# A change to a kernel

A Trainium2 kernel in raw Bass. Each change is traced through the code before it is run; then its result is given, and at the end why.

## The inputs

From the reference program:

~~~python
D_MODEL = 1024
BATCH = 1
SEQ = 512
DEPTH = 1
DEC_BATCH = 1
DEC_SEQ = 256
PAST_LEN = 128
HEAD_DIM = 64
A_Q_HEADS = 8
A_KV_HEADS = 2
A_GROUP = A_Q_HEADS // A_KV_HEADS
B_WINDOWS = (128, 512, 2048)
B_DILATIONS = (1, 4, 16)
B_N_GROUPS = len(B_WINDOWS)
B_HEADS_PER_GROUP = 4
B_HEADS = B_N_GROUPS * B_HEADS_PER_GROUP
D_FF = 4 * D_MODEL
GRID_W = 64
AXIAL_THETA = 10000.0
PARTIAL_THETA = 500000.0
PARTIAL_ROPE_DIM = HEAD_DIM // 4
Q_BLOCK = 128
EPS = 1e-6
A_Q_W = A_Q_HEADS * HEAD_DIM
A_KV_W = A_KV_HEADS * HEAD_DIM
B_W = B_HEADS * HEAD_DIM
B_OUT_W = B_HEADS_PER_GROUP * HEAD_DIM
IN_SPLITS = (A_Q_W, A_KV_W, A_KV_W, B_W, B_W, B_W, D_MODEL, D_MODEL)
IN_W = sum(IN_SPLITS)
kernel_name = "hybrid_axial_gqa_dilated_encoder"
_drawn_inputs = setup_inputs
def setup_inputs(seed: int = 0) -> dict:
    key = jax.random.key(seed)
    ks = jax.random.split(key, 13)
    f32 = jnp.float32
    def w(k, shape, fan_in):
        return jax.random.normal(k, shape, f32) * (fan_in ** -0.5)
    def gain(k, shape):
        return 1.0 + 0.02 * jax.random.normal(k, shape, f32)
    return {
        "x_prompt": jax.random.normal(ks[0], (BATCH, SEQ, D_MODEL), f32),
        "x_sample": jax.random.normal(ks[1], (DEC_BATCH, DEC_SEQ, D_MODEL), f32),
        "w_in": w(ks[2], (DEPTH, D_MODEL, IN_W), D_MODEL),
        "w_a_out": w(ks[3], (DEPTH, A_Q_W, D_MODEL), A_Q_W),
        "w_b_out": w(ks[4], (DEPTH, B_OUT_W, D_MODEL), B_OUT_W),
        "w_out": w(ks[5], (DEPTH, D_MODEL, D_MODEL), D_MODEL),
        "g_mix": gain(ks[6], (DEPTH, D_MODEL)),
        "q_gain": gain(ks[7], (DEPTH, HEAD_DIM)),
        "k_gain": gain(ks[8], (DEPTH, HEAD_DIM)),
        "g_mlp": gain(ks[9], (DEPTH, D_MODEL)),
        "w_up": w(ks[10], (DEPTH, D_MODEL, D_FF), D_MODEL),
        "w_down": w(ks[11], (DEPTH, D_FF, D_MODEL), D_FF),
        "g_final": gain(ks[12], (D_MODEL,)),
    }
def setup_inputs(seed=0):
    import zlib
    import numpy as np
    out = dict(_drawn_inputs(seed))
    spreads = {}
    factors = {'g_mix': 8.0, 'q_gain': 8.0, 'k_gain': 8.0, 'g_mlp': 9.121, 'g_final': 8.251}
    for name, (base, spread) in spreads.items():
        noise = np.random.default_rng([zlib.crc32(name.encode()), seed]).standard_normal(out[name].shape)
        drawn = base * np.exp(spread * noise) if base else spread * noise
        out[name] = __import__('jax').numpy.asarray(drawn.astype(out[name].dtype))
    for name, factor in factors.items():
        out[name] = (out[name] * factor).astype(out[name].dtype)
    return out
~~~

## The kernel

This version passes the check below. Parts that the changes do not touch are left out, as marked.

~~~python
from contextlib import ExitStack
import numpy as np
import concourse.bass as bass
from concourse import mybir
F32 = mybir.dt.float32
F32R = mybir.dt.float32r
ALU = mybir.AluOpType
ACT = mybir.ActivationFunctionType
AX_X = mybir.AxisListType.X
P = 128
D = 1024
KC = D // P
TILES, PROMPT_TILES = 6, 4
TOK = TILES * P
PROMPT, SAMPLE = 512, 256
HALF = TOK // 2
HD = 64
A_HEADS, A_KV, A_GROUP = 8, 2, 4
B_HEADS, B_GROUPS = 4, 3
FF = 4096
COLS = 512
EPS = 1e-6
SCALE = HD ** -0.5
RING = 16
MLP_STEPS = FF // COLS
# ... lines 26 to 31 stand in the diff
STAT_B = TILES * B_HEADS
STATS = STAT_A + B_GROUPS * STAT_B
def weight_blocks():
    def full(name, matrix, col, rows):
        return (name, [[(matrix, k * P, col, COLS, 0, 0, P)] for k in range(rows // P)])
    def head_pairs(name, matrix, col):
        return (name, [[(matrix, (x * A_GROUP + g) * HD, col, COLS, 0, x * HD, HD) for x in range(A_KV)]
                       for g in range(A_GROUP)])
# ... lines 40 to 46 stand in the diff
    gate_b = [full(f"gb{j}", "w_in", G_B + j * COLS, D) for j in range(2)]
# ... lines 48 to 53 left out
    branch_a, band, classes = [], [], []
# ... lines 55 to 69 left out
def make_schedule():
    blocks = weight_blocks()
    sizes = {name: len(chunks) for name, chunks in blocks}
    owner = [name for name, chunks in blocks for _ in chunks]
    branch_a, band, classes = attention_units()
    steps, units, finished, turned, fresh = [], [], set(), set(), []
    state = {"cut": 0, "tick": 0}
# ... lines 77 to 82 left out
    def unit(name, i, count, rate=0, cut=2, between=None):
        need = len(owner) - owner[::-1].index(name)
        cuts(max(0, need - state["cut"]))
        assert state["cut"] >= need
        for j in range(rate - 1):
            steps.append(("part", name, i, sizes[name] * j // rate, sizes[name] * (j + 1) // rate))
            (between or attend)()
        steps.append(("unit", name, i))
        cuts(cut)
        if i == count - 1:
            finished.add(name)
# ... lines 94 to 100 stand in the diff
            return classes.pop(0)
# ... lines 102 to 112 left out
    def attend(count=1):
        for _ in range(count):
# ... lines 115 to 134 left out
            if 0 <= i - 2 < len(units):
# ... lines 136 to 143 stand in the diff
    waiting = []
    def turn_next():
        b, t = waiting.pop(0)
        steps.append(("turn_qk", b, t))
        fresh.append([(b, t), 0])
    def rotated_unit(name, t, rate=0):
        unit(name, t, TILES, rate)
        waiting.append((name, t))
        while len(waiting) > 2:
            turn_next()
# ... lines 154 to 183 stand in the diff
                unit(name, t, TILES, rate)
                if waiting:
# ... lines 186 to 239 left out
class Plan:
    def __init__(self):
        self.blocks, self.units, self.steps = make_schedule()
        self.chunks = [c for _, chunks in self.blocks for c in chunks]
        self.start, self.index, self.size = {}, {}, {}
        n = 0
        for b, (name, chunks) in enumerate(self.blocks):
            self.start[name], self.index[name], self.size[name] = n, b, len(chunks)
            n += len(chunks)
# ... lines 249 to 258 stand in the diff
                self.turn_no[s] = len(self.turn_no)
# ... lines 260 to 263 left out
        self.landed, self.landed_total = [], [0] * RING
# ... lines 265 to 269 left out
    for u, (branch, _, _) in enumerate(units):
# ... lines 271 to 275 left out
def build(nc, x_prompt, x_sample, w_in, w_a_out, w_b_out, w_out, g_mix, q_gain, k_gain, g_mlp, w_up,
          w_down, g_final, rope_a_tab, rope_b_tab, mask_tab, ident_tab, x_turned, g_turned, y_prompt, y_sample):
    plan = Plan()
    blocks, units, steps = plan.blocks, plan.units, plan.steps
    matrices = {"w_in": w_in[0], "w_a_out": w_a_out[0], "w_b_out": w_b_out[0], "w_out": w_out[0]}
# ... lines 281 to 287 left out
    with ExitStack() as ctx:
        def sb(stack, name, shape, dt=F32):
            return stack.enter_context(nc.sbuf_tensor(name, shape, dt))
        def sem(name):
            return ctx.enter_context(nc.semaphore(name))
        st = ExitStack()
        ring_whole = sb(st, "ring_whole", [P, RING, COLS])
# ... lines 295 to 299 left out
        ident = sb(ctx, "ident", [P, P])
        band_mask = sb(ctx, "band_mask", [P, 3 * P])
        class_mask = sb(ctx, "class_mask", [P, 3, 8])
        rope_qc = sb(ctx, "rope_qc", [P, PROMPT_TILES, HD])
        rope_qs = sb(ctx, "rope_qs", [P, PROMPT_TILES, HD])
        rope_kc = sb(ctx, "rope_kc", [P, PROMPT_TILES, HD])
        rope_ks = sb(ctx, "rope_ks", [P, PROMPT_TILES, HD])
        rope_b = sb(ctx, "rope_b", [P, 10, 2, 16])
# ... lines 308 to 312 left out
        x_eps = sb(ctx, "x_eps", [P, TILES])
        x_rms = sb(ctx, "x_rms", [P, TILES])
        x_rms_c = sb(ctx, "x_rms_c", [P, TILES])
        x_rms_row = sb(ctx, "x_rms_row", [P, TOK])
# ... lines 317 to 326 stand in the diff
        xT = sb(st, "xT", [P, KC, TOK])
        st.close()
        st = ExitStack()
        q_tok = sb(st, "q_tok", [P, TILES, A_HEADS * HD])
        k_hi = sb(st, "k_hi", [P, TOK], F32R)
# ... lines 332 to 341 stand in the diff
        st.close()
        st = ExitStack()
        sb(st, "hold_r", [P, 24576 // 4])
        rope_raw = sb(st, "rope_raw", [P, 2, PROMPT_TILES, HD])
# ... lines 346 to 353 stand in the diff
        o_b = sb(st, "o_b", [P, B_GROUPS, TILES, GW])
        st.close()
        st = ExitStack()
        sb(st, "hold_o", [P, (21504 + 12288) // 4])
        oTa_hi = sb(st, "oTa_hi", [P, 4, TOK], F32R)
# ... lines 359 to 365 stand in the diff
# ... lines 366 to 371 left out
        st = ExitStack()
# ... lines 373 to 392 left out
        def banks(name):
            return [ctx.enter_context(nc.psum_tensor(f"{name}{i}", [P, 512], F32)) for i in range(2)]
        unit_ps, score_ps, turn_ps, out_ps = banks("unit_ps"), banks("score_ps"), banks("turn_ps"), banks("out_ps")
        landed = [sem(f"landed{i}") for i in range(RING)]
        x_landed = [sem(f"x_landed{i}") for i in range(TILES)]
        ident_in = sem("ident_in")
# ... lines 399 to 405 left out
# ... lines 406 to 413 stand in the diff
# ... lines 414 to 419 left out
        unit_done = sem("unit_done")
        unit_free = [sem(f"unit_free{i}") for i in range(2)]
# ... lines 422 to 434 stand in the diff
# ... lines 435 to 464 left out
        def free_of(sems, n):
            return sems[n % 2], n // 2 + 1
# ... lines 467 to 469 left out
        def tokens_of(name, t):
            if name in ("v12", "qk1", "qk2"):
                return slice(t, PROMPT, 4) if t < PROMPT_TILES else slice(PROMPT + t - 4, TOK, 2)
# ... lines 473 to 479 stand in the diff
        def class_order(branch, t):
            return (int(branch) - 1) * TILES + t
# ... lines 482 to 488 stand in the diff
# ... lines 489 to 493 left out
        def _(sp):
# ... lines 495 to 501 stand in the diff
                        sp.dma_start(ring_whole[part:part + rows, n % RING, at:at + width],
                                     matrices[matrix][row:row + rows, col:col + width]).then_inc(landed[n % RING], 16)
# ... lines 504 to 562 left out
        def _(pe):
# ... lines 564 to 570 left out
            def unit(name, i, end):
                n = plan.unit_no[("unit", name, i)]
                begin = begun.get(n, 0)
                begun[n] = end
                if begin == 0:
                    wait_bank(pe, unit_free, n)
# ... lines 577 to 584 stand in the diff
                    for c in range(2):
                        pe.wait_ge(*free_of(turn_free, plan.turn_no[("turn_b", 1, c)]))
                for k in range(begin, end):
                    if i == 0:
                        pe.wait_ge(lo_cut, first_chunk + k + 1)
                    if name == "wo0" and i == 0:
                        pe.wait_ge(*((mix_ready_0, k + 1) if k < 4 else (mix_ready_1, k - 3)))
                    slot = (first_chunk + k) % RING
                    if token_major:
                        cols = tokens_of(name, i)
                        last = split_product(out[:, :], (act_hi[:, k, cols], act_lo[:, k, cols]), ring(slot),
                                             k == 0, k == size - 1)
                    else:
                        c, h = i // 2, i % 2
                        hi, lo = {"g": (act_hi, act_lo), "a": (oTa_hi, oTa_lo),
                                  "b": (oTb_hi, oTb_lo)}[name[0] if name[0] == "g" else name[1]]
                        cols = slice(h * HALF, (h + 1) * HALF)
# ... lines 602 to 608 stand in the diff
                    if p == 2:
                        pe.wait_ge(lo_cut, k + 1)
                    for t in range(TILES):
                        if p < 2 and t % 3 == 0:
                            pe.wait_ge((x_hi, x_lo)[p], 2 * k + t // 3 + 1)
# ... lines 614 to 627 stand in the diff
                for tt in {seg[1] + seg[2] - 1 for seg in segs}:
                    pe.wait_ge(*free_of(turn_free, plan.turn_no[("turn_qk", "kva", tt)]))
# ... lines 630 to 662 left out
            def turn_p(u):
# ... lines 664 to 669 left out
# ... lines 670 to 676 stand in the diff
                if branch == "A" and u % 2 == 0:
                    return
                pe.wait_ge(*free_of(turn_free, plan.turn_no[("turn_p", u)]))
                bank = out_ps[group[u] % 2]
# ... lines 681 to 726 left out
            for s in steps:
                kind = s[0]
                if kind == "unit":
# ... lines 730 to 740 stand in the diff
                                            ident[:, :])
# ... lines 742 to 749 stand in the diff
                        last = pe.matmul(turn_ps[n % 2][:, c * P:(c + 1) * P], x_rms[:, t:t + 1].broadcast_to([P, P]),
                                         ident[:, :], start=True, stop=True)
                    last.then_inc(turned, 1)
                elif kind == "turn2":
# ... lines 754 to 759 left out
                    last.then_inc(turned, 1)
                elif kind == "turn_qk":
# ... lines 762 to 768 stand in the diff
                                            tok[:, plan.qk_no[s] % TOK_BUFS, c * P:(c + 1) * P], ident[:, :])
                    last.then_inc(turned, 1)
# ... lines 771 to 801 left out
# ... lines 802 to 808 stand in the diff
            def cut_hi(slot):
                act.activation(ring_hi[:, slot, :], ring_whole[:, slot, :], ACT.Copy).then_inc(hi_cut, 1)
# ... lines 811 to 817 left out
            def norm(x_ap, junk, n):
                act.activation(junk, x_ap, ACT.Square, accum_out=ssq[:, n % 2:n % 2 + 1]).then_inc(squares, 1)
# ... lines 820 to 857 stand in the diff
                    act.activation(v_b[:, i, GW:], bank[:, :], ACT.Copy, scale=x_rms_c[:, i:i + 1]).then_inc(unit_free[n % 2], 1)
                elif name[0] == "g":
                    c, h = i // 2, i % 2
                    part = gate[:, c, h * HALF:(h + 1) * HALF]
                    act.wait_ge(*free_of(unit_free, n))
                    act.activation(part, part, ACT.Tanh, scale=0.5).then_inc(gate_ready, 1)
            for s in steps:
# ... lines 865 to 876 left out
                elif kind == "norm":
                    t = s[1]
                    act.wait_ge(x_landed[t], 16)
                    act.activation(x_in[:, t, :], x_in[:, t, :], ACT.Square,
# ... lines 881 to 889 stand in the diff
                elif kind == "turn_r":
                    n, j = plan.turn_no[s], s[1]
                    first, width = (0, PROMPT) if j == 0 else (PROMPT, SAMPLE)
# ... lines 893 to 926 left out
                elif kind == "turn_q":
                    n, t = plan.turn_no[s], s[1]
                    act.wait_ge(turned, n + 1)
                    if t >= 2:
# ... lines 931 to 947 stand in the diff
# ... lines 948 to 1024 left out
        def _(dve):
            chain = [0]
            def link(ins):
                chain[0] += 1
                ins.then_inc(dve_step, 1)
                dve.wait_ge(dve_step, chain[0])
# ... lines 1031 to 1037 left out
                return dve.tensor_tensor(lo, src, hi.bitcast(F32), ALU.subtract)
# ... lines 1039 to 1089 stand in the diff
                                         heads, ALU.mult, ALU.add).then_inc(q_sums, 1)
                dve.wait_ge(q_roots, 1)
                link(dve.reciprocal(q_scale[:, :], q_scale[:, :]))
            def scale_gate(name, i):
# ... lines 1094 to 1100 left out
                dve.tensor_tensor(gate[:, c, cols], unit_ps[n % 2][:, 0:HALF], x_rms_row[:, cols],
                                  ALU.mult).then_inc(unit_free[n % 2], 1)
            def rotate_b(name, t):
# ... lines 1104 to 1121 stand in the diff
                dve.wait_ge(relu_done, i * 8 + v + 1)
# ... lines 1123 to 1134 left out
            def maxima(u):
# ... lines 1136 to 1140 left out
                bank = score_ps[u % 2][:, 0:ns * width]
                if branch == "A":
                    link(dve.tensor_reduce(cols, bank.rearrange("p (s w) -> p s w", s=ns), AX_X, ALU.max))
# ... lines 1144 to 1152 stand in the diff
                    mask = band_mask[:, first:first + width]
                    mask = mask.unsqueeze(1).broadcast_to(shape)
                    view = "p (s w) -> p s w"
                    split = dict(s=ns)
# ... lines 1157 to 1167 left out
            def normalise(u):
                branch, t, segs = units[u]
                ns, width = len(segs), segs[0][2] * P
                col = stat_col(branch, t, segs[0][0])
# ... lines 1172 to 1178 stand in the diff
                branch, t, segs = units[u]
                ns, h = len(segs), segs[0][0]
                col = stat_col(branch, t, h)
# ... lines 1182 to 1197 left out
            for s in steps:
# ... lines 1199 to 1207 left out
                elif kind == "roots":
                    dve.wait_ge(x_squares, TILES)
                    link(dve.tensor_scalar(x_ms[:, :], x_ssq[:, :], 1.0 / D, EPS, ALU.mult, ALU.add))
# ... lines 1211 to 1229 stand in the diff
                    t = s[1]
# ... lines 1231 to 1252 left out
                elif kind == "turn2":
                    n, t, half = plan.turn_no[s], s[1], s[2]
                    dve.wait_ge(turn_hi, plan.split_no[s] + 1)
                    at = (slice(None), slice(4 * half, 4 * half + 4), slice(t * P, (t + 1) * P))
                    last = lo_of_turn(act_hi[at], act_lo[at],
                                      turn_ps[n % 2][:, :].rearrange("p (c t) -> p c t", c=4))
                    last.then_inc(turn_free[n % 2], 1)
# ... lines 1260 to 1267 stand in the diff
                        dve.wait_ge(tables_in, 48)
# ... lines 1269 to 1291 left out
                elif kind == "turn_qk" and s[1] == "kva":
                    n, t = plan.turn_no[s], s[2]
                    dve.wait_ge(keys_hi, t + 1)
                    cols = slice(t * P, (t + 1) * P)
# ... lines 1296 to 1302 stand in the diff
                elif kind == "send_stats":
# ... lines 1304 to 1372 left out
    pos = np.arange(PROMPT)
    row, col = rope_angles(pos // 64, HD // 2, 10000.0), rope_angles(pos % 64, HD // 2, 10000.0)
    cos = np.concatenate([np.cos(row), np.cos(row), np.cos(col), np.cos(col)], 1)
    sin = np.concatenate([-np.sin(row), np.sin(row), -np.sin(col), np.sin(col)], 1)
    a = np.stack([cos, sin]).reshape(2, PROMPT_TILES, P, HD).transpose(2, 0, 1, 3)
    rows = np.arange(P)
# ... lines 1379 to 1395 left out
def kernel(**inputs):
# ... lines 1397 to 1401 left out
    rows = np.concatenate([np.asarray(inputs["x_prompt"])[0], np.asarray(inputs["x_sample"])[0]])
    tables["x_turned"] = rows.T.reshape(KC, P, TOK)
    tables["g_turned"] = np.asarray(inputs["g_mix"])[0].reshape(KC, P).T
    for name in _INS + _TABLES + _TURNED:
        a = np.ascontiguousarray(inputs[name] if name in inputs else tables[name])
        arrays[f"in_{name}"] = a
        args.append(nc.dram_tensor(f"in_{name}", a.shape, mybir.dt.from_np(a.dtype), kind="ExternalInput").ap())
    for name, n in (("y_prompt", PROMPT), ("y_sample", SAMPLE)):
        args.append(nc.dram_tensor(name, (1, n, D), F32, kind="ExternalOutput").ap())
# ... lines 1411 to 1413 left out
~~~

## The check

Each version is built for the chip and then run in the instruction-level simulator with its race detector on. The run must end, and the outputs must be finite and agree with the reference within bounds. A version can fail by a data race, a semaphore race, a deadlock, NaN or inf, wrong values, a read of memory that it has not written, or a refusal by the build. The simulator fills memory that was never written with NaN and refuses most reads of bytes that still belong to an earlier tile. The race detector takes semaphore waits and drains, with what follows from them, as order. Queue order serves between TensorE's matmuls and transposes, except in the row-tile case below; on another engine it does not order a compute instruction's write after an earlier compute instruction's read, whatever the distance. It also counts as data races, when nothing orders them, two engines on one PSUM bank and 32-partition quadrant, reads included; two matmuls from different row tiles of one tiling mode into one bank and quadrant; and two Pool instructions in which different Q7 cores both read or both write the same 16 partitions, the cores being counted from each operand's start partition. A wait on an engine's compute instruction covers its earlier compute instructions. Most reads of SBUF or PSUM bytes last written under another tensor's name are refused, padding included.

## Change 1, to the kernel above

~~~diff
--- before.py
+++ after.py
@@ -26,6 +26,7 @@
 NEG = -1.0e30
 TOK_BUFS = 2
 PT_BUFS = 3
+P_BUFS = 4
 Q_A, K_A, V_A, Q_B, K_B, V_B, G_A, G_B = 0, 512, 640, 768, 1536, 2304, 3072, 4096
 GW = B_HEADS * HD
 STAT_A = TILES * A_HEADS
@@ -40,7 +41,7 @@
     def paired(name, cols):
         return (name, [[("w_in", k * P, c, COLS // len(cols), j * (COLS // len(cols)), 0, P)
                         for j, c in enumerate(cols)] for k in range(KC)])
-    blocks = [full("qa", "w_in", Q_A, D), paired("kva", [K_A, V_B]), paired("qk0", [Q_B, K_B]),
+    blocks = [paired("kva", [K_A, V_B]), full("qa", "w_in", Q_A, D), paired("qk0", [Q_B, K_B]),
               full("v12", "w_in", V_B + GW, D), paired("qk1", [Q_B + GW, K_B + GW]),
               paired("qk2", [Q_B + 2 * GW, K_B + 2 * GW])]
     gate_a = [full(f"ga{j}", "w_in", G_A + j * COLS, D) for j in range(2)]
@@ -94,7 +95,7 @@
     def next_unit():
         if branch_a:
             last_keys = branch_a[0][2][0][1] + branch_a[0][2][0][2] - 1
-            return branch_a.pop(0) if ("kva", last_keys) in turned else None
+            return branch_a.pop(0) if ("kva", last_keys) in turned and "scaled" in state else None
         if len(units) % 2:
             return (classes if units[-1][0] in "12" else band).pop(0)
         if classes and ("qk" + classes[0][0], classes[0][1] + 1) in turned:
@@ -136,8 +137,8 @@
                 steps.append(("turn_p", i - 2))
             if paired and not early:
                 steps.append(("scores_pair", i))
-            if i < len(units):
-                steps.append(("scores", i))
+            if paired:
+                steps.extend([("softmax", i), ("softmax", i + 1)])
             if 0 <= i - 3 < len(units):
                 steps.append(("pv", i - 3))
             state["tick"] += 1
@@ -154,30 +155,33 @@
     for k in range(KC):
         steps.append(("x_turned", k, 0))
         cuts(1)
-        steps += [("x_turned", k, 1), ("qa_pass", k)]
-    finished.add("qa")
+        steps += [("x_turned", k, 1), ("kva_pass", k)]
+    finished.add("kva")
     steps.append(("tables",))
     for j in range(KC):
         cuts(1)
         if j < TILES:
             steps.append(("norm", j))
     steps.append(("roots",))
-    def take_qa(t):
-        steps.append(("take_qa", t))
-    take_qa(0)
-    take_qa(1)
-    for t in range(TILES):
-        unit("kva", t, TILES, 3)
-        if t == 1:
-            steps += [("turn_r", 0), ("turn_r", 1)]
-        waiting.append(("kva", t))
-        if t + 2 < TILES:
-            take_qa(t + 2)
-            if t + 2 == TILES - 1:
-                steps.append(("scale_q",))
-        while len(waiting) > 1:
+    keys_left = list(range(TILES))
+    def take_keys():
+        if keys_left:
+            t = keys_left.pop(0)
+            steps.append(("take_kva", t))
+            waiting.append(("kva", t))
+        if len(waiting) > 2 or (waiting and not keys_left):
             turn_next()
         attend(1)
+    take_keys()
+    take_keys()
+    for t in range(TILES):
+        unit("qa", t, TILES, 3, between=take_keys)
+        if t == 3:
+            steps += [("turn_r", 0), ("turn_r", 1)]
+        take_keys()
+    assert not waiting
+    steps.append(("scale_q",))
+    state["scaled"] = True
     for name, rate in (("qk0", 3), ("v12", 3), ("qk1", 3), ("qk2", 3)):
         for t in range(TILES):
             if name == "v12":
@@ -249,10 +253,7 @@
         self.owner = [b for b, (_, chunks) in enumerate(self.blocks) for _ in chunks]
         self.unit_no, self.turn_no, self.qk_no = {}, {}, {}
         self.split_no = {}
-        self.square_no = {}
         for s in self.steps:
-            if s[0] == "take_qa" or s[:2] == ("unit", "kva"):
-                self.square_no[s] = len(self.square_no)
             if s[0] == "unit":
                 self.unit_no[s] = len(self.unit_no)
             elif s[0] in ("turn_qk", "turn_q", "turn_r", "turn_p", "turn_b", "turn2"):
@@ -317,10 +318,9 @@
         g_col = sb(ctx, "g_col", [P, KC])
         ssq = sb(ctx, "ssq", [P, 2])
         rms = sb(ctx, "rms", [P, 2])
-        k_ssq = sb(ctx, "k_ssq", [P, A_KV])
-        k_rms = sb(ctx, "k_rms", [P, A_KV])
+        k_ssq = sb(ctx, "k_ssq", [P, TILES * A_KV])
+        k_rms = sb(ctx, "k_rms", [P, TILES * A_KV])
         q_scale = sb(ctx, "q_scale", [P, STAT_A])
-        qk_sq = sb(ctx, "qk_sq", [P, 512])
         q_hi = sb(ctx, "q_hi", [P, 2, A_GROUP, P], F32R)
         q_lo = sb(ctx, "q_lo", [P, 2, A_GROUP, P], F32R)
         st = ExitStack()
@@ -332,10 +332,10 @@
         k_lo = sb(st, "k_lo", [P, TOK], F32R)
         v_a = sb(st, "v_a", [P, TILES, A_KV * HD])
         oT_a = sb(st, "oT_a", [P, 4, TOK])
-        probs = sb(st, "probs", [P, 2, 512])
+        probs = sb(st, "probs", [P, P_BUFS, 512])
         probsT = sb(st, "probsT", [P, PT_BUFS, 512])
         tok = sb(st, "tok", [P, TOK_BUFS, 512])
-        rot = sb(st, "rot", [P, 512])
+        rot = sb(st, "rot", [P, P])
         qkT_c = sb(st, "qkT_c", [P, 4, 512])
         v_b = sb(st, "v_b", [P, TILES, B_GROUPS * GW])
         qkT_0 = sb(st, "qkT_0", [P, 4, TOK])
@@ -346,8 +346,11 @@
         qk_gain = sb(st, "qk_gain", [P, 2, HD])
         st.close()
         st = ExitStack()
-        sb(st, "hold_n", [P, (41984 + (TOK_BUFS + PT_BUFS - 2) * 2048 + 2048) // 4])
+        sb(st, "hold_n", [P, (41984 + (TOK_BUFS + PT_BUFS + P_BUFS - 4) * 2048 + 512) // 4])
         rot_q = sb(st, "rot_q", [P, 512])
+        q_sq = sb(st, "q_sq", [P, 512])
+        k_sq = sb(st, "k_sq", [P, TILES, P])
+        sb(st, "hold_s", [P, 1024 // 4])
         x_in = sb(st, "x_in", [P, TILES, D])
         st.close()
         st = ExitStack()
@@ -359,7 +362,7 @@
         oTa_lo = sb(st, "oTa_lo", [P, 4, TOK], F32R)
         oTb_hi = sb(st, "oTb_hi", [P, 2, TOK], F32R)
         oTb_lo = sb(st, "oTb_lo", [P, 2, TOK], F32R)
-        sb(st, "hold_g", [P, 4096 // 4 + (TOK_BUFS + PT_BUFS - 4) * 512])
+        sb(st, "hold_g", [P, 2560 // 4 + (TOK_BUFS + PT_BUFS + P_BUFS - 6) * 512])
         gate = sb(st, "gate", [P, 4, TOK])
         st.close()
         st = ExitStack()
@@ -406,8 +409,6 @@
         x_sqrt = sem("x_sqrt")
         x_roots = sem("x_roots")
         rms_spread = sem("rms_spread")
-        qa_done = sem("qa_done")
-        qa_free = sem("qa_free")
         gate_ready = sem("gate_ready")
         q_sums = sem("q_sums")
         rope_in = sem("rope_in")
@@ -422,13 +423,17 @@
         turned = sem("turned")
         turn_hi = sem("turn_hi")
         turn_free = [sem(f"turn_free{i}") for i in range(2)]
-        qk_squares = sem("qk_squares")
+        q_squares = sem("q_squares")
+        k_squared = sem("k_squared")
+        k_sums = sem("k_sums")
+        kva_done = sem("kva_done")
+        kva_copied = sem("kva_copied")
+        kva_free = sem("kva_free")
+        qk_copied = sem("qk_copied")
         q_roots = sem("q_roots")
         k_roots = sem("k_roots")
-        tok_ready = sem("tok_ready")
         keys_hi = sem("keys_hi")
         qa_squared = sem("qa_squared")
-        q_ready = sem("q_ready")
         scored = sem("scored")
         maxed = sem("maxed")
         expd = sem("expd")
@@ -473,7 +478,7 @@
             return slice(t * P, (t + 1) * P)
         def block_end(b):
             name = blocks[b][0]
-            if name == "qa":
+            if name == "kva":
                 return 0
             return plan.unit_no[("unit", name, 7 if name[0] in "gy" else TILES - 1)] + 1
         last_of_tile = {units[u][1]: u for u in range(len(units)) if units[u][0] == "A"}
@@ -482,7 +487,16 @@
         def class_buffer(branch, t):
             return class_order(branch, t) % 4
         band_end = max(u for u, unit in enumerate(units) if unit[0] == "0") + 1
-        qa_banks = unit_ps + score_ps + out_ps
+        kva_banks = turn_ps + score_ps + out_ps
+        def rotated(name, t):
+            if name == "kva":
+                return kva_free, t + 1
+            return free_of(unit_free, plan.unit_no[("unit", name, t)])
+        rotations = [("kva", t) for t in range(TILES)] + [(b, t) for b in ("qk0", "qk1", "qk2") for t in range(TILES)]
+        assert [s[1:] for s in plan.qk_no] == rotations
+        def wait_tok(eng, q):
+            if q >= TOK_BUFS:
+                eng.wait_ge(turned, plan.turn_no[("turn_qk",) + rotations[q - TOK_BUFS]] + 1)
         def piece(k, half):
             return slice(None), k, slice(half * HALF, (half + 1) * HALF)
         def gate_no(name, i):
@@ -495,7 +509,7 @@
             def load_chunks(ns):
                 for n in ns:
                     if RING <= n < RING + KC:
-                        sp.wait_ge(qa_done, TILES)
+                        sp.wait_ge(kva_done, TILES)
                     elif n >= RING:
                         sp.wait_ge(unit_done, block_end(plan.owner[n - RING]))
                     for matrix, row, col, width, at, part, rows in plan.chunks[n]:
@@ -577,8 +591,6 @@
                 out = unit_ps[n % 2]
                 first_chunk, size = plan.start[name], plan.size[name]
                 token_major = name[:2] not in ("ga", "gb", "ya", "yb")
-                if name == "kva" and i < 2 and begin == 0:
-                    pe.wait_ge(qa_free, i + 1)
                 if name == "ya0" and i == 0:
                     pe.wait_ge(oa_ready, 4)
                 if name == "yb0" and i == 0:
@@ -602,7 +614,7 @@
                         last = split_product(out[:, 0:HALF], ring(slot, slice(c * P, (c + 1) * P)),
                                              (hi[:, k, cols], lo[:, k, cols]), k == 0, k == size - 1)
                 return last
-            def qa_pass(k):
+            def kva_pass(k):
                 for p in range(3):
                     if p == 0:
                         pe.wait_ge(hi_cut, k + 1)
@@ -614,14 +626,14 @@
                         tokens = slice(t * P, (t + 1) * P)
                         sta = (act_lo if p == 1 else act_hi)[:, k, tokens]
                         mov = (ring_lo if p == 2 else ring_hi)[:, k, :]
-                        last = pe.matmul(qa_banks[t][:, :], sta, mov, start=(k == 0 and p == 0),
+                        last = pe.matmul(kva_banks[t][:, :], sta, mov, start=(k == 0 and p == 0),
                                          stop=(k == KC - 1 and p == 2))
                         if k == KC - 1 and p == 2:
-                            last.then_inc(qa_done, 1)
+                            last.then_inc(kva_done, 1)
             def scores_a(u):
                 _, t, segs = units[u]
                 if u == 0:
-                    pe.wait_ge(qa_free, TILES)
+                    pe.wait_ge(kva_free, TILES)
                 else:
                     pe.wait_ge(expd, u)
                 pe.wait_ge(*free_of(turn_free, plan.turn_no[("turn_q", t)]))
@@ -670,7 +682,7 @@
                 wait_bank(pe, turn_free, n)
                 for b in range(width):
                     last = pe.transpose(turn_ps[n % 2][:, b * P:(b + 1) * P],
-                                        probs[:, u % 2, b * P:(b + 1) * P], ident[:, :])
+                                        probs[:, u % P_BUFS, b * P:(b + 1) * P], ident[:, :])
                 last.then_inc(turned, 1)
             def pv(u):
                 branch, t, segs = units[u]
@@ -730,11 +742,11 @@
                     unit(s[1], s[2], plan.size[s[1]]).then_inc(unit_done, 1)
                 elif kind == "part":
                     unit(s[1], s[2], s[4])
-                elif kind == "qa_pass":
-                    qa_pass(s[1])
+                elif kind == "kva_pass":
+                    kva_pass(s[1])
                 elif kind == "turn_q":
                     n, t = plan.turn_no[s], s[1]
-                    pe.wait_ge(q_ready, t + 1)
+                    pe.wait_ge(*free_of(unit_free, plan.unit_no[("unit", "qa", t)]))
                     wait_bank(pe, turn_free, n)
                     for c in range(A_GROUP):
                         last = pe.transpose(turn_ps[n % 2][:, c * P:(c + 1) * P], q_tok[:, t, c * P:(c + 1) * P],
@@ -742,8 +754,6 @@
                     last.then_inc(turned, 1)
                 elif kind == "turn_r":
                     n, j = plan.turn_no[s], s[1]
-                    if n == 0:
-                        pe.wait_ge(ident_in, 16)
                     pe.wait_ge(x_roots, 1)
                     wait_bank(pe, turn_free, n)
                     for c, t in enumerate(range(4) if j == 0 else range(4, TILES)):
@@ -762,7 +772,9 @@
                     n = plan.turn_no[s]
                     if n == 0:
                         pe.wait_ge(ident_in, 16)
-                    pe.wait_ge(tok_ready, plan.qk_no[s] + 1)
+                    if n < 2:
+                        pe.wait_ge(kva_free, 2)
+                    pe.wait_ge(*rotated(s[1], s[2]))
                     wait_bank(pe, turn_free, n)
                     for c in range(1 if s[1] == "kva" else 4):
                         last = pe.transpose(turn_ps[n % 2][:, c * P:(c + 1) * P],
@@ -802,7 +814,9 @@
         @block.scalar
         def _(act):
             act.dma_start(g_col[:, :], g_turned).then_inc(gain_in, 16)
-            act.dma_start(ring_whole[:, 0, :], matrices["w_in"][0:P, Q_A:Q_A + COLS]).then_inc(landed[0], 16)
+            for matrix, row, col, width, at, part, rows in plan.chunks[0]:
+                act.dma_start(ring_whole[part:part + rows, 0, at:at + width],
+                              matrices[matrix][row:row + rows, col:col + width]).then_inc(landed[0], 16)
             act.wait_ge(dve_step, 1)
             class_at = [u for u, (branch, _, _) in enumerate(units) if branch in "12"]
             act.activation(rms[:, 0:1], eps[:, :], ACT.Sqrt)
@@ -820,38 +834,30 @@
                 act.wait_ge(squares, n + 1)
                 act.activation(rms[:, n % 2:n % 2 + 1], ssq[:, n % 2:n % 2 + 1], ACT.Sqrt, scale=1.0 / D,
                                bias=eps[:, :]).then_inc(roots, 1)
-            def tok_buffer(q):
-                if q >= TOK_BUFS:
-                    before = next(x for x, m in plan.qk_no.items() if m == q - TOK_BUFS)
-                    act.wait_ge(turned, plan.turn_no[before] + 1)
-                return tok[:, q % TOK_BUFS, :]
-            def take_qa(t):
-                act.wait_ge(qa_done, t + 1)
-                act.wait_ge(qk_squares, plan.square_no[("take_qa", t)])
-                act.activation(qk_sq[:, :], qa_banks[t][:, :], ACT.Square).then_inc(qa_squared, 1)
+            def take_kva(t):
+                bank = kva_banks[t]
+                act.wait_ge(x_roots, 1)
+                act.activation(v_a[:, t, :], bank[:, P:2 * P], ACT.Copy, scale=x_rms[:, t:t + 1])
+                act.activation(v_b[:, t, 0:GW], bank[:, 2 * P:], ACT.Copy,
+                               scale=x_rms[:, t:t + 1]).then_inc(kva_copied, 1)
             def take_unit(name, i):
                 n = plan.unit_no[("unit", name, i)]
                 bank = unit_ps[n % 2]
-                if name in ("kva", "qk0", "qk1", "qk2"):
+                if name == "qa":
+                    act.wait_ge(unit_done, n + 1)
+                    if i:
+                        act.wait_ge(q_squares, i)
+                    act.activation(q_sq[:, :], bank[:, :], ACT.Square).then_inc(qa_squared, 1)
+                elif name in ("qk0", "qk1", "qk2"):
                     q = plan.qk_no[("turn_qk", name, i)]
                     act.wait_ge(unit_done, n + 1)
-                    buf = tok_buffer(q)
-                    if name == "kva":
-                        act.wait_ge(x_roots, 1)
-                        act.wait_ge(qk_squares, plan.square_no[("unit", "kva", i)])
-                        act.activation(qk_sq[:, 0:P], bank[:, 0:P], ACT.Square)
-                        act.activation(v_a[:, i, :], bank[:, P:2 * P], ACT.Copy, scale=x_rms[:, i:i + 1])
-                        act.activation(v_b[:, i, 0:GW], bank[:, 2 * P:], ACT.Copy, scale=x_rms[:, i:i + 1])
-                        act.activation(buf[:, 0:P], bank[:, 0:P], ACT.Copy).then_inc(unit_free[n % 2], 1)
-                    else:
-                        if name != "qk0":
-                            act.wait_ge(rms_spread, 2)
-                        scale = (x_rms if name == "qk0" else x_rms_c)[:, i:i + 1]
-                        act.activation(buf, bank[:, :], ACT.Copy, scale=scale).then_inc(unit_free[n % 2], 1)
-                    if name == "kva":
-                        act.wait_ge(qk_squares, plan.square_no[("unit", "kva", i)] + 1)
-                        act.activation(k_rms[:, :], k_ssq[:, :], ACT.Sqrt, scale=1.0 / HD,
-                                       bias=x_eps[:, i:i + 1]).then_inc(k_roots, 1)
+                    wait_tok(act, q)
+                    if name != "qk0":
+                        act.wait_ge(rms_spread, 2)
+                    scale = (x_rms if name == "qk0" else x_rms_c)[:, i:i + 1]
+                    act.activation(tok[:, q % TOK_BUFS, :].rearrange("p (h d) -> p h d", d=HD)[:, :, 16:],
+                                   bank[:, :].rearrange("p (h d) -> p h d", d=HD)[:, :, 16:], ACT.Copy,
+                                   scale=scale).then_inc(qk_copied, 1)
                 elif name == "v12":
                     act.wait_ge(unit_done, n + 1)
                     act.wait_ge(rms_spread, 2)
@@ -881,9 +887,14 @@
                                    accum_out=x_ssq[:, t:t + 1]).then_inc(x_squares, 1)
                 elif kind == "roots":
                     act.wait_ge(x_means, 1)
+                    for t in range(TILES):
+                        act.wait_ge(kva_done, t + 1)
+                        act.activation(k_sq[:, t, :], kva_banks[t][:, 0:P], ACT.Square).then_inc(k_squared, 1)
                     act.activation(x_rms[:, :], x_ms[:, :], ACT.Sqrt).then_inc(x_sqrt, 1)
-                elif kind == "take_qa":
-                    take_qa(s[1])
+                    act.wait_ge(k_sums, 1)
+                    act.activation(k_rms[:, :], k_ssq[:, :], ACT.Sqrt, scale=1.0 / HD).then_inc(k_roots, 1)
+                elif kind == "take_kva":
+                    take_kva(s[1])
                 elif kind == "scale_q":
                     act.wait_ge(q_sums, 1)
                     act.activation(q_scale[:, :], q_scale[:, :], ACT.Sqrt).then_inc(q_roots, 1)
@@ -931,17 +942,17 @@
                         act.wait_ge(scored, last_of_tile[t - 2] + 1)
                     act.activation(q_hi[:, t % 2, :, :], turn_ps[n % 2][:, :].rearrange("p (h t) -> p h t", h=A_GROUP),
                                    ACT.Copy).then_inc(turn_hi, 1)
-                elif kind == "scores":
+                elif kind == "softmax":
                     u = s[1]
                     branch, t, segs = units[u]
                     act.wait_ge(maxed, u + 1)
-                    if branch == "A" and u >= 2:
-                        act.wait_ge(turned, plan.turn_no[("turn_p", u - 2)] + 1)
-                    src = score_ps[u % 2] if branch == "A" else probs[:, u % 2, :]
+                    if branch == "A" and u >= P_BUFS:
+                        act.wait_ge(turned, plan.turn_no[("turn_p", u - P_BUFS)] + 1)
+                    src = score_ps[u % 2] if branch == "A" else probs[:, u % P_BUFS, :]
                     at = 0
                     for j, (h, k0, nk) in enumerate(segs):
                         col = stat_col(branch, tile_of(units[u], segs[j]), h)
-                        last = act.activation(probs[:, u % 2, at:at + nk * P], src[:, at:at + nk * P], ACT.Exp,
+                        last = act.activation(probs[:, u % P_BUFS, at:at + nk * P], src[:, at:at + nk * P], ACT.Exp,
                                               bias=neg_max[:, col:col + 1],
                                               scale=q_scale[:, col:col + 1] if branch == "A" else 1.0,
                                               accum_out=den[:, col:col + 1])
@@ -1039,51 +1050,58 @@
             def lo_of_half(hi, lo, src):
                 return dve.scalar_tensor_tensor(lo, src, 0.5, hi.bitcast(F32), ALU.mult, ALU.subtract)
             def rotate_q(t):
-                bank, buf = qa_banks[t], q_tok[:, t, :]
+                n = plan.unit_no[("unit", "qa", t)]
+                bank = unit_ps[n % 2]
                 pos = t % PROMPT_TILES
                 dve.wait_ge(qa_squared, t + 1)
                 dve.tensor_reduce(q_scale[:, t * A_HEADS:(t + 1) * A_HEADS],
-                                  qk_sq[:, :].rearrange("p (h d) -> p h d", d=HD), AX_X, ALU.add).then_inc(qk_squares, 1)
+                                  q_sq[:, :].rearrange("p (h d) -> p h d", d=HD), AX_X, ALU.add).then_inc(q_squares, 1)
                 if t:
-                    dve.wait_ge(q_ready, t)
+                    dve.wait_ge(*rotated("qa", t - 1))
                 pairs = bank[:, :].rearrange("p (h a x e) -> p h a x e", h=A_HEADS, a=2, x=2)
                 turned_pairs = rot_q[:, :].rearrange("p (h a x e) -> p h a x e", h=A_HEADS, a=2, x=2)
                 sines = rope_qs[:, pos, :].rearrange("p (a x e) -> p a x e", a=2, x=2)
                 for x in range(2):
-                    dve.tensor_tensor(turned_pairs[:, :, :, x, :], pairs[:, :, :, 1 - x, :],
-                                      sines[:, :, x, :].unsqueeze(1).broadcast_to([P, A_HEADS, 2, 16]), ALU.mult)
-                heads = dict(k=A_KV, g=A_GROUP)
-                buf = buf.rearrange("p (g k d) -> p k g d", **heads)
-                dve.tensor_tensor(buf, bank[:, :].rearrange("p (k g d) -> p k g d", **heads),
-                                  rope_qc[:, pos, :].unsqueeze(1).unsqueeze(1).broadcast_to([P, A_KV, A_GROUP, HD]),
-                                  ALU.mult).then_inc(qa_free, 1)
-                dve.wait_ge(qa_free, t + 1)
-                dve.tensor_tensor(buf, buf, rot_q[:, :].rearrange("p (k g d) -> p k g d", **heads),
-                                  ALU.add).then_inc(q_ready, 1)
+                    last = dve.tensor_tensor(turned_pairs[:, :, :, x, :], pairs[:, :, :, 1 - x, :],
+                                             sines[:, :, x, :].unsqueeze(1).broadcast_to([P, A_HEADS, 2, 16]), ALU.mult)
+                link(last)
+                heads = bank[:, :].rearrange("p (h d) -> p h d", d=HD)
+                link(dve.tensor_tensor(heads, heads, rope_qc[:, pos, :].unsqueeze(1).broadcast_to([P, A_HEADS, HD]),
+                                       ALU.mult))
+                split = dict(k=A_KV, g=A_GROUP)
+                dve.tensor_tensor(q_tok[:, t, :].rearrange("p (g k d) -> p k g d", **split),
+                                  bank[:, :].rearrange("p (k g d) -> p k g d", **split),
+                                  rot_q[:, :].rearrange("p (k g d) -> p k g d", **split),
+                                  ALU.add).then_inc(unit_free[n % 2], 1)
             def rotate_k(t):
                 q = plan.qk_no[("turn_qk", "kva", t)]
-                n = plan.unit_no[("unit", "kva", t)]
-                nh, width = A_KV, A_KV * HD
-                buf = tok[:, q % TOK_BUFS, 0:width]
+                bank = kva_banks[t]
                 pos = t % PROMPT_TILES
-                dve.wait_ge(*free_of(unit_free, n))
-                if q:
-                    dve.wait_ge(tok_ready, q)
-                dve.tensor_reduce(k_ssq[:, :], qk_sq[:, 0:width].rearrange("p (h d) -> p h d", d=HD), AX_X,
-                                  ALU.add).then_inc(qk_squares, 1)
-                heads = buf.rearrange("p (h d) -> p h d", d=HD)
-                dve.wait_ge(k_roots, t + 1)
-                link(dve.reciprocal(k_rms[:, :], k_rms[:, :]))
-                link(dve.tensor_tensor(heads, heads, k_rms[:, :].unsqueeze(2).broadcast_to([P, nh, HD]), ALU.mult))
-                pairs = buf.rearrange("p (h a x e) -> p h a x e", h=nh, a=2, x=2)
-                turned_pairs = rot[:, 0:width].rearrange("p (h a x e) -> p h a x e", h=nh, a=2, x=2)
+                heads = bank[:, 0:P].rearrange("p (h d) -> p h d", d=HD)
+                dve.wait_ge(kva_copied, t + 1)
+                link(dve.tensor_tensor(heads, heads, k_rms[:, t * A_KV:(t + 1) * A_KV].unsqueeze(2)
+                                       .broadcast_to([P, A_KV, HD]), ALU.mult))
+                if t:
+                    dve.wait_ge(*rotated("kva", t - 1))
+                pairs = bank[:, 0:P].rearrange("p (h a x e) -> p h a x e", h=A_KV, a=2, x=2)
+                turned_pairs = rot[:, 0:P].rearrange("p (h a x e) -> p h a x e", h=A_KV, a=2, x=2)
                 sines = rope_ks[:, pos, :].rearrange("p (a x e) -> p a x e", a=2, x=2)
                 for x in range(2):
                     last = dve.tensor_tensor(turned_pairs[:, :, :, x, :], pairs[:, :, :, 1 - x, :],
-                                             sines[:, :, x, :].unsqueeze(1).broadcast_to([P, nh, 2, 16]), ALU.mult)
+                                             sines[:, :, x, :].unsqueeze(1).broadcast_to([P, A_KV, 2, 16]), ALU.mult)
                 link(last)
-                link(dve.tensor_tensor(heads, heads, rope_kc[:, pos, :].unsqueeze(1).broadcast_to([P, nh, HD]), ALU.mult))
-                dve.tensor_tensor(buf, buf, rot[:, 0:width], ALU.add).then_inc(tok_ready, 1)
+                link(dve.tensor_tensor(heads, heads, rope_kc[:, pos, :].unsqueeze(1).broadcast_to([P, A_KV, HD]),
+                                       ALU.mult))
+                wait_tok(dve, q)
+                dve.tensor_tensor(tok[:, q % TOK_BUFS, 0:P], bank[:, 0:P], rot[:, 0:P], ALU.add).then_inc(kva_free, 1)
+            def key_norms():
+                dve.wait_ge(k_squared, TILES)
+                link(dve.tensor_reduce(k_ssq[:, :], k_sq[:, :, :].rearrange("p t (h d) -> p (t h) d", d=HD), AX_X, ALU.add))
+                sums = k_ssq[:, :].rearrange("p (t h) -> p t h", h=A_KV)
+                dve.scalar_tensor_tensor(sums, x_eps[:, :].unsqueeze(2).broadcast_to([P, TILES, A_KV]), float(HD), sums,
+                                         ALU.mult, ALU.add).then_inc(k_sums, 1)
+                dve.wait_ge(k_roots, 1)
+                link(dve.reciprocal(k_rms[:, :], k_rms[:, :]))
             def scale_queries():
                 heads = q_scale[:, :].rearrange("p (t h) -> p t h", h=A_HEADS)
                 dve.scalar_tensor_tensor(heads, x_eps[:, :].unsqueeze(2).broadcast_to([P, TILES, A_HEADS]), float(HD),
@@ -1104,18 +1122,22 @@
                 q = plan.qk_no[("turn_qk", name, t)]
                 n = plan.unit_no[("unit", name, t)]
                 row = t % PROMPT_TILES if name == "qk0" else 4 + t
-                front = tok[:, q % TOK_BUFS, :].rearrange("p (h d) -> p h d", d=HD)[:, :, 0:16]
+                rms = (x_rms if name == "qk0" else x_rms_c)[:, t:t + 1]
+                front = unit_ps[n % 2][:, :].rearrange("p (h d) -> p h d", d=HD)[:, :, 0:16]
                 other = rot[:, 0:P].rearrange("p (h d) -> p h d", d=16)
                 cos = rope_b[:, row, 0, :].unsqueeze(1).broadcast_to([P, 8, 16])
-                dve.wait_ge(*free_of(unit_free, n))
-                dve.wait_ge(tok_ready, q)
+                dve.wait_ge(unit_done, n + 1)
+                dve.wait_ge(*rotated(*rotations[q - 1]))
                 for x in range(2):
-                    last = dve.tensor_tensor(other[:, :, 8 * x:8 * x + 8], front[:, :, 8 - 8 * x:16 - 8 * x],
-                                             rope_b[:, row, 1, 8 * x:8 * x + 8].unsqueeze(1)
-                                             .broadcast_to([P, 8, 8]), ALU.mult)
+                    last = dve.scalar_tensor_tensor(other[:, :, 8 * x:8 * x + 8], front[:, :, 8 - 8 * x:16 - 8 * x], rms,
+                                                    rope_b[:, row, 1, 8 * x:8 * x + 8].unsqueeze(1)
+                                                    .broadcast_to([P, 8, 8]), ALU.mult, ALU.mult)
                 link(last)
-                link(dve.tensor_tensor(front, front, cos, ALU.mult))
-                dve.tensor_tensor(front, front, other, ALU.add).then_inc(tok_ready, 1)
+                link(dve.scalar_tensor_tensor(front, front, rms, cos, ALU.mult, ALU.mult))
+                wait_tok(dve, q)
+                dve.wait_ge(qk_copied, q - TILES + 1)
+                dve.tensor_tensor(tok[:, q % TOK_BUFS, :].rearrange("p (h d) -> p h d", d=HD)[:, :, 0:16], front, other,
+                                  ALU.add).then_inc(unit_free[n % 2], 1)
             def square_up(i, v):
                 h, c = v // 4, v % 4
                 cols = slice(h * HALF, (h + 1) * HALF)
@@ -1144,9 +1166,9 @@
                     dve.scalar_tensor_tensor(cols, cols, -1.0, q_scale[:, col:col + ns], ALU.mult,
                                              ALU.mult).then_inc(maxed, 1)
                     return
-                if u >= 2:
-                    dve.wait_ge(turned, plan.turn_no[("turn_p", u - 2)] + 1)
-                dst = probs[:, u % 2, 0:ns * width]
+                if u >= P_BUFS:
+                    dve.wait_ge(turned, plan.turn_no[("turn_p", u - P_BUFS)] + 1)
+                dst = probs[:, u % P_BUFS, 0:ns * width]
                 if branch == "0":
                     first = (segs[0][1] - t + 1) * P
                     shape = [P, ns, width]
@@ -1172,7 +1194,7 @@
                 dve.wait_ge(expd, u + 1)
                 link(dve.reciprocal(den[:, col:col + ns], den[:, col:col + ns]))
                 for s in range(ns):
-                    part = probs[:, u % 2, s * width:(s + 1) * width]
+                    part = probs[:, u % P_BUFS, s * width:(s + 1) * width]
                     last = dve.tensor_scalar(part, part, den[:, col + s:col + s + 1], None, ALU.mult)
                 last.then_inc(probs_scaled, 1)
             def take_out(u):
@@ -1211,19 +1233,20 @@
                     dve.tensor_scalar(x_eps[:, :], x_ms[:, :], EPS, None, ALU.mult).then_inc(x_means, 1)
                     dve.wait_ge(x_sqrt, 1)
                     dve.reciprocal(x_rms[:, :], x_rms[:, :]).then_inc(x_roots, 1)
+                    key_norms()
                 elif kind == "turn_r" and s[1] == 1:
                     dve.wait_ge(*free_of(turn_free, plan.turn_no[("turn_r", 0)]))
                     dve.wait_ge(*free_of(turn_free, plan.turn_no[s]))
-                    dve.wait_ge(tok_ready, plan.qk_no[("turn_qk", "kva", 1)] + 1)
+                    dve.wait_ge(*rotated("qa", 3))
                     for j, (first, r) in enumerate(((0, 4), (PROMPT, 2))):
                         row = x_rms_row[:, first:first + r * P].rearrange("p (a r) -> p r a", r=r)
-                        picked = rot[:, 0:r * P].rearrange("p (r a) -> p r a", r=r)
+                        picked = rot_q[:, 0:r * P].rearrange("p (r a) -> p r a", r=r)
                         link(dve.tensor_tensor(picked, row, ident[:, :].unsqueeze(1).broadcast_to([P, r, P]), ALU.mult))
                         dve.tensor_reduce(x_rms_c[:, first // P:first // P + r], picked, AX_X,
                                           ALU.add).then_inc(rms_spread, 1)
                         dve.wait_ge(rms_spread, j + 1)
-                elif kind == "take_qa":
-                    rotate_q(s[1])
+                elif kind == "take_kva":
+                    rotate_k(s[1])
                 elif kind == "scale_q":
                     scale_queries()
                 elif kind == "norm2":
@@ -1260,8 +1283,8 @@
                 elif kind == "unit":
                     name, i = s[1], s[2]
                     n = plan.unit_no[s]
-                    if name == "kva":
-                        rotate_k(i)
+                    if name == "qa":
+                        rotate_q(i)
                     elif name[0] == "g":
                         scale_gate(name, i)
                     elif name in ("qk0", "qk1", "qk2"):
@@ -1296,7 +1319,7 @@
                     lo_of_turn(k_hi[:, cols], k_lo[:, cols], turn_ps[n % 2][:, 0:P]).then_inc(turn_free[n % 2], 1)
                 elif kind == "divide":
                     normalise(s[1])
-                elif kind == "scores":
+                elif kind == "softmax":
                     maxima(s[1])
                 elif kind == "pv":
                     take_out(s[1])
~~~

### Trace

1. The hunks, in order.
- `P_BUFS = 4` is new.
- Weight order: `kva` first, `qa` second.
- `next_unit` holds branch A until `"scaled"` is set.
- `attend` issues `softmax` steps in pairs instead of `scores`.
- Schedule: `kva_pass`, `take_kva`, `qa` as ordinary units, `scale_q` after them.
- `square_no` is removed.
- SBUF: `k_ssq` and `k_rms` widen to 12 columns, `qk_sq` goes, `probs` has 4 slots, `rot` shrinks to 128 columns, `q_sq` and `k_sq` are new, and the holds are resized.
- Semaphores: new `q_squares`, `k_squared`, `k_sums`, `kva_done`, `kva_copied`, `kva_free`, `qk_copied`; `qa_done`, `qa_free`, `qk_squares`, `tok_ready` and `q_ready` are removed.
- `block_end` tests `kva`; `kva_banks = turn_ps + score_ps + out_ps`; helpers `rotated` and `wait_tok`.
- SP waits on `kva_done`.
- PE: `kva_pass`, `scores_a` waits on `kva_free`, `turn_q` on `unit_free`, `turn_qk` on `rotated`.
- ACT: chunk 0 load, `take_kva`, `qa` squares, a B copy of columns 16 onward, key norms in `roots`.
- DVE: `rotate_q`, `rotate_k` and `rotate_b` work in place in PSUM; `key_norms`; `rot_q` as scratch in `turn_r`; `probs` indexed by `P_BUFS`.

2. Layout of the aliased stacks. The old `hold_n` was 41984 + 3·2048 + 2048 = 50176 bytes. Per partition, `q_tok` is 12288, `k_hi` and `k_lo` 3072 each, `v_a` 3072, `oT_a` 12288, which sums to 33792. Old: `probs` 4096, `probsT` 6144, `tok` 4096, `rot` 2048 gives 50176, in agreement. New: 33792 + 8192 + 6144 + 4096 + 512 = 52736, and the new hold is 41984 + 5·2048 + 512 = 52736. So `rot_q` starts at `qkT_c`. `rot_q` 2048, `q_sq` 2048, `k_sq` 3072 and `hold_s` 1024 make 8192, the size of `qkT_c`, so `x_in` still starts at `v_b`. `hold_g` goes from 6144 to 2560 + 3·2048 = 8704, a growth of 2560, the same as `probs` (+4096) and `rot` (−1536). The growth is partly offset by `qk_sq`; no total can be formed.

3. `take_kva` on ACT writes `v_b`, which aliases `x_in`. The squares of `x_in` precede `x_squares`, then `x_means`, which ACT waits for in `roots`. The bank reads follow `act.wait_ge(kva_done, t + 1)` in `roots`, earlier on the same queue. Does DVE touch the same bank meanwhile? `rotate_k` begins with `dve.wait_ge(kva_copied, t + 1)`, which covers both copies and the earlier `k_sq` square. For t = 0 the bank is `turn_ps[0]`, for t = 5 `out_ps[1]`; ACT at tile t+1 and DVE at tile t use different banks. Closed.

4. `key_norms`. `k_squared` reaches 6, DVE reduces, links, and adds `x_eps·64`, where `x_eps` was written before `x_means`, which ACT waited for before `k_squared`. ACT takes the root with `scale=1.0 / HD`: sqrt(ssq/64 + x_eps), the old formula. No cycle appears: ACT emits `x_sqrt` before waiting on `k_sums`, and DVE needs `x_sqrt` first.

5. `turn_qk` for keys writes `turn_ps`, which now also holds key tiles 0 and 1. `if n < 2: pe.wait_ge(kva_free, 2)` orders the first two turns after `rotate_k(1)`. The first turn is issued in the third `take_keys` call, when `waiting` has 3 entries. `rotate_k(2)` calls `wait_tok(dve, 2)`, needing turn 0; that turn is on PE and needs only `kva_free` 2, so it proceeds. `rotate_k(5)` needs the turn of tile 3, which needs `kva_free` 4. The waits resolve.

6. `rotate_q`. ACT squares `bank[:, :]` after `unit_done`, and DVE starts with `dve.wait_ge(qa_squared, t + 1)`, so its bank accesses follow ACT's. `q_sq` reuse is guarded by `act.wait_ge(q_squares, i)`. The final add has one PSUM input and one SBUF input, which is legal, and fp32 PSUM writes are legal. The sine multiplies (through the second) and the in-place cosine multiply are linked, and `unit_free[n % 2]` rises once per unit. `rot_q` reuse waits on `rotated("qa", t - 1)`. This place holds.

7. `rotate_b` against the ACT copy, first trip `qk0`, t = 0: q = 6, n = 6, bank `unit_ps[0]`. ACT runs `act.wait_ge(unit_done, n + 1)`, `wait_tok(act, q)`, then the Copy that reads `bank[:, :]...[:, :, 16:]` and increments `qk_copied`. DVE runs `dve.wait_ge(unit_done, n + 1)` and `dve.wait_ge(*rotated(*rotations[q - 1]))`, which is `kva_free` ≥ 6, long met. It then reads `front`, columns 0:16 of each head of the same `unit_ps[0]`, in two `scalar_tensor_tensor` instructions, links, and writes `front` in place.

8. Is DVE ordered after the ACT copy before those accesses? The only wait on it is `dve.wait_ge(qk_copied, q - TILES + 1)`, value 1 for q = 6, and it stands after `link(dve.scalar_tensor_tensor(front, front, rms, cos, ...))`, ahead of the last add only. Is ACT ordered after DVE instead? Its waits are `unit_done`, `turned` for rotation q − 2, and `rms_spread`; none comes from this `rotate_b`. Lines of `rotate_b` visible in the hunk run from its head to its end, so no other wait lies between. Both engines are released by the same `unit_done` value 7 and use all 128 partitions. The Trainium skill, "PSUM — Partial Sum Buffer", states that two engines on one bank and quadrant collide even at disjoint columns and even when both only read. The check counts this as a data race. In the old code DVE worked in `tok` after `unit_free`, which ACT raised, so the bank had one reader. The same gap recurs at the middle trip (`qk1`, t = 0, q = 12) and the last (`qk2`, t = 5, q = 23, `qk_copied` 18).

9. Remaining places, briefly. The DVE `turn_r` step waits on `rotated("qa", 3)` before using `rot_q`, ends on `rms_spread`, and `rotate_q(4)` follows on the queue after that wait. `probs[:, u % P_BUFS]` reuse waits on `turn_p` of u − 4 on both engines. The `scores_pair` handling and `wait_bank` are left out, as is the count behind `landed[0]` for the two-part chunk 0. `scores_a(0)` waits for `kva_free` 6, which frees `score_ps` and `out_ps`.

10. Weighing. Steps 2 to 6 close on printed lines, and the build should accept the operands. The first open fault is step 8: at the first `qk0` unit, the ACT Copy and the DVE reads and in-place write on `unit_ps[0]` have no order between them on any schedule. The forecast is a data race of the PSUM bank kind.

Verdict before the run: it fails with a data race (chance of passing: 4 in 100).

### Result

The version failed with a data race.

~~~text
PsumBankConflict: PSUM bank conflict (core 0): DVE READ(unit_ps0) and the earlier Activation READ(unit_ps0) both use PSUM bank 0, partitions 0-31, and nothing orders them: the earlier instruction is Activation instruction #89 and engine DVE is only synchronized with Activation instructions through #87.
Prior Instruction I-5627 : ACT Activation wait:S[turned]>=5 out=[dt.float32@tok_set+16:[[1024, 128], [64, 8], [1, 48]]] in=[dt.float32@unit_ps0_set+16:[[512, 128], [64, 8], [1, 48]], 0, dt.float32@x_rms_set:[[6, 128], [1, 1]], 0] func=ActivationFunctionType.Copy  update:S[qk_copied]++1
Current Instruction I-6976 : DVE TensorScalarPtr wait:S[kva_free]>=6 out=[dt.float32@rot_set:[[128, 128], [16, 8], [1, 8]]] in=[dt.float32@unit_ps0_set+8:[[512, 128], [64, 8], [1, 8]], dt.float32@x_rms_set:[[6, 128], [1, 1]], dt.float32@rope_b_set+16:[[320, 128], [0, 8], [1, 8]]] op0=AluOpType.mult reverse0=False op1=AluOpType.mult reverse1=False apply_transpose=False is_tensor_scalar_addr=False is_scalar_tensor_tensor=True is_tensor_tensor_scan=False negate_second_output=False 
~~~

## Trying a fix

Step 8 found this fault. I-5627 is the ACT Copy of columns 16 onward from `unit_ps0`, raising `qk_copied`. I-6976 is the first DVE read of `front`, released at `kva_free` 6. The `qk_copied` wait stands after those accesses, so it must precede them.

~~~diff
--- before.py
+++ after.py
@@ -1129,4 +1129,5 @@
                 dve.wait_ge(unit_done, n + 1)
                 dve.wait_ge(*rotated(*rotations[q - 1]))
+                dve.wait_ge(qk_copied, q - TILES + 1)
                 for x in range(2):
                     last = dve.scalar_tensor_tensor(other[:, :, 8 * x:8 * x + 8], front[:, :, 8 - 8 * x:16 - 8 * x], rms,
@@ -1136,5 +1137,4 @@
                 link(dve.scalar_tensor_tensor(front, front, rms, cos, ALU.mult, ALU.mult))
                 wait_tok(dve, q)
-                dve.wait_ge(qk_copied, q - TILES + 1)
                 dve.tensor_tensor(tok[:, q % TOK_BUFS, :].rearrange("p (h d) -> p h d", d=HD)[:, :, 0:16], front, other,
                                   ALU.add).then_inc(unit_free[n % 2], 1)
~~~

Every DVE access to the bank now follows the ACT copy, with counts 1 to 18 for q = 6 to 23. The next use of the bank still waits for `unit_free`. No cycle arises: the same wait already stood before the last add, and the ACT copy needs nothing from the DVE instructions it now precedes. The risk is a later fault in the `softmax` pairing, `probs` slots or aliased buffers, which the first report may have hidden. Chance of passing: 85 in 100.

The patched version passed the check.

The run confirms that the moved `qk_copied` wait closes the race, and no softmax, `probs` or aliasing fault appeared behind it; the patched version was not run on a chip. The patch cures the fault and keeps the in-place rotation. It gives up the overlap of the ACT copy with the DVE accesses to `front`, which the bank rule forbids. DVE's `unit_done` wait stays, now redundant but harmless. The sentence in the try that the next use of the bank waits for `unit_free` rests on `wait_bank`, whose lines are left out.

## Why change 1 failed

The rule comes from the Trainium skill, "PSUM — Partial Sum Buffer": two engines on one bank and quadrant collide, at disjoint columns and read against read included. Before the change DVE worked in `tok`, after ACT raised `unit_free`. A chip would be harmed too when the accesses overlap: the skill reports `PSUM_COLLISION`, status 1004 and wrong read data (not run here).

The trace in hindsight. Step 8 decided it, on the numbers of step 7. One word of step 2 is false: `x_in` does not "still" start at `v_b`. Before the change it directly followed `rot_q`, 2048 bytes into the 8192 of `qkT_c`, and the change moved it to `v_b`. The verdict does not rest on this. Step 8's list of ACT waits includes `rms_spread`, which applies only when `name != "qk0"`. Step 5's "The waits resolve" and step 9's remarks on `scores_pair`, `wait_bank` and the `landed[0]` count rested on left-out lines, and step 2 could form no space total. So step 10's "Steps 2 to 6 close on printed lines" claims too much. Step 5's "needs only `kva_free` 2" is also too strong: turn 0 waits for `ident_in` 16 as well, and the `qa` part issued before it stands ahead of it in PE's queue. The patched version differs only in `rotate_b` and passes, which settles those doubts for the build and the simulator.

To carry over. When a change makes an engine work directly in a PSUM bank that another engine also accesses, check that one of the two waits for the other's accesses before its own first access to the shared bank and quadrant, not only before its last instruction there. Disjoint columns and read-only access give no exemption within one bank and quadrant.
